# A change to a kernel

A Trainium2 kernel in raw Bass. Each change is traced through the code before it is run; then its result is given, and at the end why.

## The inputs

From the reference program:

~~~python
D_MODEL = 1024
BATCH = 1
SEQ = 256
DEPTH = 2
GRID_W = 64
CTX_LEN = 256
HEAD_DIM = 64
Q_BLOCK = 128
ROPE_THETA = 10000.0
EPS = 1e-6
N_MOD = 6
POOL_GROUPS = 4
POOL_WINDOWS = (2, 4, 8, 16)
POOL_GROUP_DIM = 64
POOL_WIDTH = POOL_GROUPS * POOL_GROUP_DIM
DIFF_HEADS = 6
DIFF_V_DIM = 2 * HEAD_DIM
DIFF_QK_WIDTH = DIFF_HEADS * 2 * HEAD_DIM
DIFF_WIDTH = DIFF_HEADS * DIFF_V_DIM
EVEN_IN_SIZES = (POOL_WIDTH, DIFF_QK_WIDTH, DIFF_QK_WIDTH, DIFF_WIDTH)
EVEN_OUT = POOL_WIDTH + DIFF_WIDTH
GQA_HEADS = 8
GQA_KV_HEADS = 2
GQA_REP = GQA_HEADS // GQA_KV_HEADS
NA_HEADS = 8
NA_WIN_ROWS = 8
NA_WIN_COLS = 16
ODD_IN_SIZES = (GQA_HEADS * HEAD_DIM, GQA_KV_HEADS * HEAD_DIM, GQA_KV_HEADS * HEAD_DIM,
                NA_HEADS * HEAD_DIM, NA_HEADS * HEAD_DIM, NA_HEADS * HEAD_DIM)
ODD_OUT = (GQA_HEADS + NA_HEADS) * HEAD_DIM
PEER_HEADS = 8
PEER_N_KEYS = 128
PEER_N_EXPERTS = PEER_N_KEYS * PEER_N_KEYS
PEER_KEY_DIM = 128
PEER_TOPK = 16
PEER_BLOCK = 128
~~~

The reference program's inputs, by name, type and shape:

~~~text
x: float32 [1, 256, 1024]
c: float32 [1, 1024]
ctx: float32 [1, 256, 1024]
c_ctx: float32 [1024]
l0_ada_w: float32 [1024, 6144]
l0_ada_b: float32 [6144]
l0_norm1: float32 [1024]
l0_norm2: float32 [1024]
l0_w_in: float32 [1024, 2560]
l0_w_out: float32 [1024, 1024]
l0_pool_w: float32 [4, 64, 64]
l0_pool_scale: float32 [256]
l0_diff_qnorm: float32 [64]
l0_diff_knorm: float32 [64]
l0_lambda_q1: float32 [64]
l0_lambda_k1: float32 [64]
l0_lambda_q2: float32 [64]
l0_lambda_k2: float32 [64]
l0_diff_subln: float32 [128]
l0_peer_wq: float32 [1024, 2048]
l0_peer_keys: float32 [8, 2, 128, 128]
l0_peer_u: float32 [16384, 1024]
l0_peer_v: float32 [16384, 1024]
l1_ada_w: float32 [1024, 6144]
l1_ada_b: float32 [6144]
l1_norm1: float32 [1024]
l1_norm2: float32 [1024]
l1_w_in: float32 [1024, 2304]
l1_w_out: float32 [1024, 1024]
l1_gqa_qnorm: float32 [64]
l1_gqa_knorm: float32 [64]
l1_na_qnorm: float32 [64]
l1_na_knorm: float32 [64]
l1_na_rpb: float32 [8, 15, 31]
l1_peer_wq: float32 [1024, 2048]
l1_peer_keys: float32 [8, 2, 128, 128]
l1_peer_u: float32 [16384, 1024]
l1_peer_v: float32 [16384, 1024]
~~~

## The kernel

This version passes the check below. Parts that the changes do not touch are left out, as marked.

~~~python
from contextlib import ExitStack
import numpy as np
import concourse.bass as bass
from concourse import mybir
F32 = mybir.dt.float32
F32R = mybir.dt.float32r
U32 = mybir.dt.uint32
ALU = mybir.AluOpType
ACT = mybir.ActivationFunctionType
AX_X = mybir.AxisListType.X
ds = bass.ds
P = 128
D = 1024
KT = D // P
NCTX, NLAT = 256, 256
NT = NCTX + NLAT
HD = 64
EPS = 1e-6
LAM_INIT = 0.2
HEADS = 8
KEYS = 128
TOPK = 16
NEG = -3.0e38
CW = 256
CHUNK = KT * CW
RAW = 4
ADA_CH = 6 * D // CW
IN_CH = (10, 9)
OUT_CH = D // CW
WQ_CH = HEADS
PEER_CH = 128
GROUPS = PEER_CH // 2
PARTS = [("ada", 0, ADA_CH), ("in", 0, IN_CH[0]), ("out", 0, OUT_CH), ("wq", 0, WQ_CH), ("peer", 0, PEER_CH),
         ("in", 1, IN_CH[1]), ("out", 1, OUT_CH), ("wq", 1, WQ_CH), ("peer", 1, PEER_CH)]
ADA_BODY = ADA_CH // 2
ADA_ROUNDS = 4 * (1 + ADA_CH // HEADS) // RAW
ADA_HEAD = ADA_CH // HEADS
N0, M0, KIND = {}, {}, []
_m = 0
for _what, _l, _k in PARTS:
    N0[_what, _l], M0[_what, _l] = len(KIND), _m
    for _j in range(_k):
        KIND.append((_what, _l, _j))
# ... lines 44 to 46 left out
N_CHUNKS = len(KIND)
N_OF_M = [n for n, k in enumerate(KIND) if k[0] != "ada"]
N_OF_ADA = [[n for n, k in enumerate(KIND) if k[:2] == ("ada", l)] for l in range(2)]
SMALL_SIZES = [("c", KT * 2), ("ada_b", 2 * 48), ("norm", 4 * KT), ("gain", 6), ("subln", 1), ("pscale", 2),
# ... lines 51 to 56 left out
SMALL_W = _at
ARENA = 18432
A_Q, A_K0, A_V0, A_U, A_YP = 0, 3072, 6144, 9216, 10240
A_K1, A_V1, A_BIAS = 2048, 4608, 7168
A_CS, A_TMP, A_POOLM = 11264, 11776, 15872
A_QJ, A_KEYS, A_REP, A_CAND, A_CREP, A_EQ = 0, 1024, 3072, 3584, 4608, 5632
A_SMALL, A_IDXG, A_IDXT = 7680, 8704, 10240
A_WCH, A_ONEHOT = 0, 11776
A_WG, A_W2, A_ACC, A_GE, A_PT = 0, 4096, 12288, 16384, 17408
A_EQ1 = 16384
A_WIDE, B_NARROW = 3, 4
N_CAND = A_WIDE * TOPK + (TOPK - A_WIDE) * B_NARROW
TL = 32
NA_COLS, GRID_W = 16, 64
TILES = {
# ... lines 72 to 74 left out
VUNITS = {
# ... lines 76 to 78 left out
UNITS, DONE = {}, {}
_post = _v = 0
for _l in range(2):
    for _c in range(IN_CH[_l]):
# ... lines 83 to 85 left out
        for _w, _j in _units:
            for _tt in range(1 if _w == "t" else 4):
                if (_w, _j) == _units[-1] and _tt == (0 if _w == "t" else 3):
                    DONE[_l, _w, _j, _tt] = ("split_used", M0["in", _l] + _c + 1)
                elif _w == "t":
                    _post += 1
# ... lines 92 to 95 left out
class Steps:
    def __init__(self, sem):
        self.sem, self.n = sem, 0
    def inc(self):
        self.n += 1
        return self.sem, 1
    def restart(self):
        self.n = 0
def backbone(nc, xT, small, stream, poolm, cs, bias, keys, out):
    with ExitStack() as ctx:
        def sb(name, shape, dt=F32):
            return ctx.enter_context(nc.sbuf_tensor(name, shape, dt))
        sems = {}
        def sem(name):
            if name not in sems:
                sems[name] = ctx.enter_context(nc.semaphore(name))
            return sems[name]
        wdram = nc.dram_tensor("gate_matrix", (P, NT // TL, KEYS, TL), F32, kind="Internal").ap()
        x = sb("x", [P, KT, NT])
        h_hi = sb("h_hi", [P, KT, NT], F32R)
        h_lo = sb("h_lo", [P, KT, NT], F32R)
        raw = sb("raw", [P, RAW, CHUNK])
        w_hi = sb("w_hi", [P, 2, CHUNK], F32R)
        w_lo = sb("w_lo", [P, 2, CHUNK], F32R)
        p_hi = sb("p_hi", [P, 4, NT], F32R)
        p_lo = sb("p_lo", [P, 4, NT], F32R)
        sm = sb("sm", [P, SMALL_W])
        mod = sb("mod", [P, 2, 48, 2])
        gainmod = sb("gainmod", [P, 4, KT, 2])
        silu_c = sb("silu_c", [P, KT, 2])
        lamv = sb("lamv", [P, 8])
        sub8 = sb("sub8", [P, 1])
        ada_row = sb("ada_row", [2, 2, CW])
        stats = sb("stats", [P, 2, 8])
        gate = sb("gate", [P, 1])
        sub_ss = sb("sub_ss", [P, 24])[:]
        sub_dev = sb("sub_dev", [P, 24])[:]
        arena_at = (nc.sbuf_base + 31) // 32 * 32
        arena = sb("arena", [P, ARENA])
        w_more = nc.alloc_sbuf_tensor_at("w_more", [P, 4, CHUNK], F32R, offset=arena_at + 4 * A_W2)
        bank = [ctx.enter_context(nc.psum_tensor(f"bank{i}", [P, 512], F32)) for i in range(8)]
        def view(at, *shape):
            n = int(np.prod(shape))
            v = arena[:, at:at + n]
            if len(shape) == 2:
                v = v.rearrange("p (a b) -> p a b", a=shape[0])
            elif len(shape) == 3:
                v = v.rearrange("p (a b c) -> p a b c", a=shape[0], b=shape[1])
            return v
        def small_of(name, a=0, b=None):
            lo, hi = SMALL[name]
            return sm[:, lo + a:(hi if b is None else lo + b)]
        ident, blockones, rotT, iota, ones = (small_of(n) for n in ("ident", "blockones", "rotT", "iota", "ones"))
        c_in = small_of("c").rearrange("p (a s) -> p a s", s=2)
        rw = [raw[:, s, :].rearrange("p (k n) -> p k n", k=KT) for s in range(RAW)]
        wsplit = [(w_hi[:, s, :], w_lo[:, s, :]) for s in range(2)]
        wsplit += [(w_more[:, 2 * s, :], w_more[:, 2 * s + 1, :]) for s in range(2)]
        wk = [tuple(w.rearrange("p (k n) -> p k n", k=KT) for w in pair) for pair in wsplit]
        tmp = [view(A_TMP + 512 * i, 512) for i in range(8)]
        sq, qg, std = tmp[0:2], tmp[2:4], tmp[4:6]
        t1, t2 = [tmp[6][:, 0:256], tmp[6][:, 256:512]], [tmp[7][:, 0:256], tmp[7][:, 256:512]]
        cos_sin = view(A_CS, 2, NLAT)
        q_of = {0: view(A_Q, 6, NT), 1: view(A_Q, 8, NLAT)}
        k_of = {0: view(A_K0, 6, NT), 1: view(A_K1, 5, NT)}
        v_of = {0: view(A_V0, 4, 768), 1: view(A_V1, 4, 640)}
        u_tok, y_pool, pool_m = view(A_U, 4, 256), view(A_YP, 2, NT), view(A_POOLM, 4, 2, 256)
        na_bias = view(A_BIAS, 16, 256)
        STREAMS = ((0, NCTX, NT), (1, 0, NCTX))
        def streams(c0):
            return [s for s in STREAMS if s[1] >= c0]
        def first_col(l, peer):
            return NCTX if l == 1 else 0
        def slot_of(m):
            for l in range(2):
                if 0 <= m - M0["peer", l] < PEER_CH:
                    return m % 2 + 2 * ((m - M0["peer", l]) // 2 % 2)
            return m % 2
        def chunk_ready(eng, n, i=0):
            eng.wait_ge(sem(f"raw_ready{n % RAW}"), i * 16 + 16 * (n // RAW + 1))
        def split_hi(act, m, i=0, per=0, rounds=None):
            chunk_ready(act, N_OF_M[m], i * (per // RAW if rounds is None else rounds))
            back = 4 if any(2 <= m - M0["peer", l] < PEER_CH for l in range(2)) else 2
            if m >= back:
                act.wait_ge(sem("split_used"), i * per + (m - back + 1))
            act.activation(wsplit[slot_of(m)][0], raw[:, N_OF_M[m] % RAW, :], ACT.Copy).then_inc(sem("hi_done"), 1)
        def split_lo(eng, m, i=0, per=0):
            eng.wait_ge(sem("hi_done"), i * per + (m + 1))
            hi, lo = wsplit[slot_of(m)]
            eng.tensor_tensor(lo, raw[:, N_OF_M[m] % RAW, :], hi, ALU.subtract).then_inc(sem(f"lo_done{m % 2}"), 1)
        def lo_ready(eng, m, i=0, per=0):
            eng.wait_ge(sem(f"lo_done{m % 2}"), i * (per // 2) + (m // 2 + 1))
        def split_ready(pe, m, i=0, per=0):
            lo_ready(pe, m, i, per)
        def mm3(pe, dst, pairs):
            last = None
            for k, ((ah, al), (bh, bl)) in enumerate(pairs):
                pe.matmul(dst, ah, bh, start=(k == 0), stop=False)
                pe.matmul(dst, al, bh, start=False, stop=False)
                last = pe.matmul(dst, ah, bl, start=False, stop=(k == len(pairs) - 1))
            return last
        def feature_tile(pe, dst, slot, col, c0, come=None):
            for k in range(KT):
                if come is not None:
                    pe.wait_ge(sem(come[0]), come[1] + k + 1)
                ah, al = (w[:, k, col:col + P] for w in wk[slot])
                pe.matmul(dst, ah, h_hi[:, k, c0:NT], start=(k == 0), stop=False)
                pe.matmul(dst, al, h_hi[:, k, c0:NT], start=False, stop=False)
                last = pe.matmul(dst, ah, h_lo[:, k, c0:NT], start=False, stop=(k == KT - 1))
            return last
        def norm_t(kt):
            return tmp[3 + kt % 3]
        def mixer_out(l, kt):
            if l == 1:
                return q_of[1][:, kt, :]
            return y_pool[:, kt, :] if kt < 2 else q_of[0][:, kt - 2, :]
        def masks(ntt):
            return [[view(at + 1024 * a, 64, TOPK)[:, 0:ntt * TOPK, :] for a in range(2)] for at in (A_EQ, A_EQ1)]
        def indices(b):
            return view(A_SMALL + 704 + 128 * b, 128).bitcast(U32).rearrange("p (t s k) -> p t s k", t=4, s=2)
        def attention_units(l):
            if l == 0:
                return [(h, c, NT if c >= NCTX else NCTX, h, (P * h,), None)
                        for h in range(6) for c in (NCTX, NCTX + P, 0, P)]
            units = [(j, c, NT, 0, (0, HD), None) for j in range(4) for c in (0, P)]
            return units + [(4 + j, P * b, NT, 1 + j, (P + P * j, P + P * j + HD), (4 * j + b, 4 * j + 2 + b))
                            for j in range(4) for b in range(2)]
        block = ctx.enter_context(nc.Block())
        @block.sync
        def _(sp):
            def raw_free(n, i=0, per=0):
                what, l, j = KIND[n - RAW]
                if what == "ada":
                    sp.wait_ge(sem("ada_used"), i * per + (ADA_CH * l + j + 1))
                else:
                    lo_ready(sp, M0[what, l] + j, i, per)
            def load(n, i=0, per=0):
                if n >= RAW:
                    raw_free(n, i, per)
                src = stream[n] if isinstance(i, int) else stream[ds(i * per + n, 1)].rearrange("a p n -> (a p) n")
                sp.dma_start(raw[:, n % RAW, :], src).then_inc(sem(f"raw_ready{n % RAW}"), 16)
            sp.dma_start(sm[:], small).then_inc(sem("small_in"), 16)
            sp.dma_start(x[:], xT).then_inc(sem("x_in"), 16)
            for n in range(RAW):
                load(n)
            sp.dma_start(view(A_CS, 2 * NLAT), cs).then_inc(sem("cs_in0"), 16)
            sp.dma_start(view(A_POOLM, 2048), poolm).then_inc(sem("poolm_in"), 16)
            with sp.Fori(0, ADA_CH // RAW - 1) as i:
                for k in range(RAW):
                    load(RAW + k, i, RAW)
            wq0 = N0["wq", 0]
            for n in range(ADA_CH, wq0 + 1):
                load(n)
            for h in range(HEADS):
                load(wq0 + (1 + ADA_HEAD) * (h + 1))
                for k in range(ADA_HEAD):
                    load(wq0 + (1 + ADA_HEAD) * h + 1 + k)
            def peer(l):
                n0 = N0["peer", l]
                tokens = NT - first_col(l, True)
                for n in range(n0 if l else n0 + 1, n0 + RAW):
                    load(n)
                with sp.Fori(0, tokens // (2 * TL)) as i:
                    for c in range(2):
                        sp.wait_ge(sem(f"w_evac{l}"), i * 16 + (4 + 8 * c + 8))
                        sp.dma_start(wdram[:, ds(i * 2 + c, 1)].rearrange("p a b c -> p (a b c)"),
                                     view(A_WCH + 4096 * c, 4096)).then_inc(sem(f"w_out{l}_{c}"), 16)
                load(n0 + RAW)
                for c in range(2):
                    sp.wait_ge(sem(f"w_out{l}_{c}"), 16 + 16 * (tokens // (2 * TL)))
                def gates(w, b):
                    ntc = tokens // TL
                    sp.dma_start(view(A_WG + 2048 * b, 16, 4 * TL)[:, 0:ntc, :],
                                 wdram[:, 0:ntc, ds(w * 4, 4), :].rearrange("p a b c -> p a (b c)"))\
                      .then_inc(sem(f"w_in{l}_{b}"), 16)
                gates(0, 0)
                gates(1, 1)
                with sp.Fori(0, GROUPS // 4 - 1) as i:
                    for half in range(2):
                        for k in range(4):
                            load(n0 + RAW + 1 + 4 * half + k, i, 8)
                        sp.wait_ge(sem(f"pm_done{l}"), i * 8 + (2 + 4 * half + 4))
                        gates(i * 2 + (2 + half), half)
                for n in range(n0 + PEER_CH - 3, n0 + PEER_CH):
                    load(n)
            peer(0)
            for n in range(N0["in", 1], N0["peer", 1]):
                load(n)
            peer(1)
            for half in range(2):
                tiles = slice(KT // 2 * half, KT // 2 * (half + 1))
                sp.wait_ge(sem("x_done"), KT + KT // 2 * (half + 1))
                sp.dma_start(out[:, tiles, :], x[:, tiles, NCTX:NT]).then_inc(sem("out_done"), 16)
            sp.wait_ge(sem("out_done"), 32)
        @block.tensor
        def _(pe):
            def ada_chunk(l, c, i, rounds):
                n = N_OF_ADA[l][c]
                row = bank[6 if c % 2 else 4][0:2, 0:CW]
                chunk_ready(pe, n, i * rounds)
                pe.wait_ge(sem(f"row_evac{l}"), i * ADA_BODY + (c + 1))
                for kt in range(KT):
                    last = pe.matmul(row, silu_c[:, kt, :], rw[n % RAW][:, kt, :], start=(kt == 0), stop=(kt == KT - 1))
                last.then_inc(sem("ada_used"), 1)
            def ada_turn(l, c, i):
                if c == 0:
                    pe.wait_ge(sem(f"mod_evac{l}"), i + 1)
                pe.wait_ge(sem(f"row_evac{l}"), i * ADA_BODY + (c + 3))
                for half in range(2):
                    last = pe.matmul(bank[7][:, 4 * c + 2 * half:4 * c + 2 * half + 2],
                                     ada_row[0:2, c % 2, half * P:half * P + P], ident[0:2, 0:2], start=True, stop=True)
                last.then_inc(sem(f"mod_turned{l}"), 1)
            def ada(l):
                pe.wait_ge(sem("silu_done"), 1)
                pe.sem_inc(sem(f"mod_turned{l}"), 2)
                with pe.Fori(0, 2) as i:
                    ada_chunk(l, 0, i, ADA_BODY // RAW)
                    for c in range(1, ADA_BODY):
                        ada_chunk(l, c, i, ADA_BODY // RAW)
                        ada_turn(l, c - 1, i)
                    ada_turn(l, ADA_BODY - 1, i)
            def norm(q):
                c0 = 0 if q < 3 else NCTX
                if q == 2:
                    pe.wait_ge(sem("x_done"), 6)
                for kt in range(KT):
                    pe.wait_ge(sem("nsq"), KT * q + kt + 1)
                    pe.matmul(bank[5][:, c0:NT], ones, sq[kt % 2][:, c0:NT], start=(kt == 0),
                              stop=(kt == KT - 1)).then_inc(sem("nsq_used"), 1)
            def project(l):
                m0 = M0["in", l]
                tiles, vunits = TILES[l], VUNITS[l]
                nt = len(tiles)
# ... lines 328 to 395 left out
                def scores(u):
                    j, qc, nk, kj, _, _ = units[u]
                    if u >= 2:
                        pe.wait_ge(sem("exp_done"), 2 * (base + u - 1))
                    for i in range(2):
                        rows = slice(HD * i, HD * i + HD)
                        pe.matmul(bank[2 * (u % 2) + i][:, 0:nk], qv[rows, j, qc:qc + P], kv[rows, kj, 0:nk],
                                  start=True, stop=True).then_inc(sem("scores_done"), 1)
                def turn(u):
                    nk = units[u][2]
                    pe.wait_ge(sem("probs_done"), base + u + 1)
                    if u >= (2 if l == 0 else 1):
                        pe.wait_ge(sem("turned_evac"), base + u - 1 if l == 0 else base + u)
                    for i in range(1 + l):
                        for kb in range(nk // P):
                            dst = bank[4 + (u % 2 if l == 0 else i)][:, kb * P:kb * P + P]
                            last = pe.transpose(dst, tmp[2 * (u % 2) + i][:, kb * P:kb * P + P], ident)
                    last.then_inc(sem("turned"), 1)
# ... lines 414 to 439 left out
            def subln():
                for h in range(6):
                    pe.wait_ge(sem("sub_diag"), h + 1)
                    if h >= 2:
                        pe.wait_ge(sem("ylo"), 2 + h - 1)
                    for qt in range(4):
                        cols = slice(P * qt, P * qt + P)
                        last = pe.matmul(bank[h % 2][:, cols], q_of[0][:, h, cols], sq[h % 2][:, cols],
                                         start=True, stop=True)
                    last.then_inc(sem("sub_turned"), 1)
            def project_out(l):
                c0 = first_col(l, True)
                for c in range(OUT_CH):
                    m = M0["out", l] + c
                    split_ready(pe, m)
                    for jj in range(2):
                        dt = 2 * c + jj
                        if dt >= 2:
                            pe.wait_ge(sem("out_evac"), KT * l + dt - 1)
                        last = feature_tile(pe, bank[2 + dt % 2][:, c0:NT], m % 2, P * jj, c0,
                                            None if dt else ("ylo", KT * l))
                        last.then_inc(sem("split_used" if jj else "out_in"), 1)
            def choose(l):
                c0 = first_col(l, True)
                tokens = NT - c0
                m0, qj = M0["wq", l], view(A_QJ, 2, NT)
                kv = view(A_KEYS, 16, KEYS)
                pe.wait_ge(sem(f"keys_in{l}"), 16)
                pe.sem_inc(sem(f"w_done{l}"), 4)
                pe.sem_inc(sem(f"sc_done{l}"), 2)
                if l == 0:
                    pe.sem_inc(sem("mod_turned1"), 2)
                with pe.Fori(0, 2) as i:
                    def query(j):
                        if j % 2 == 0:
                            split_ready(pe, m0 + j // 2, i, 4)
                        pe.wait_ge(sem(f"qj_done{l}"), i * 8 + (j + 1))
                        last = feature_tile(pe, bank[j % 2][:, 0:tokens], (m0 + j // 2) % 2, P * (j % 2), c0,
                                            ("nlo", KT * (2 * l + 1)) if j == 0 else None)
                        last.then_inc(sem("split_used" if j % 2 else f"qj_in{l}"), 1)
                    def score(j):
                        pe.wait_ge(sem(f"qj_done{l}"), i * 8 + (j + 3))
                        pe.wait_ge(sem(f"sc_free{l}"), i * 8 + (j + 1))
                        for tt in range(tokens // P):
                            last = pe.matmul(bank[2 + j % 2][:, tt * P:tt * P + P], qj[:, j % 2, tt * P:tt * P + P],
                                             kv[:, ds(i * 8 + j, 1), :].rearrange("p a b -> p (a b)"),
                                             start=True, stop=True)
                        last.then_inc(sem(f"sc_done{l}"), 1)
                    def ada_of(h):
                        for c in range(ADA_HEAD * h, ADA_HEAD * h + ADA_HEAD):
                            ada_chunk(1, c, i, ADA_ROUNDS)
                            if c:
                                ada_turn(1, c - 1, i)
# ... lines 493 to 501 left out
            def turn_choices(l):
                ntt = (NT - first_col(l, True)) // P
                idxg = view(A_IDXG, 3, 4, P)
                pe.wait_ge(sem(f"chosen{l}"), HEADS)
                for a in range(3):
                    for tt in range(ntt):
                        last = pe.transpose(bank[4 + a][:, tt * P:tt * P + P], idxg[:, a, tt, :], ident)
                    last.then_inc(sem("choices_turned"), 1)
            def build(l):
                tokens = NT - first_col(l, True)
                oh = view(A_ONEHOT, 4, 8, P)
                with pe.Fori(0, tokens // (2 * TL)) as i:
                    for b in range(16):
                        pe.wait_ge(sem(f"oh_gated{l}"), i * 16 + (b + 1))
                        pe.wait_ge(sem(f"w_evac{l}"), i * 16 + (b + 1))
                        for t in range(4):
                            last = pe.matmul(bank[4 + b % 4][:, t * P:t * P + P], oh[:, b % 4, t, :],
                                             oh[:, b % 4, 4 + t, :], start=True, stop=True)
                        last.then_inc(sem(f"w_done{l}"), 1)
            def up(l, g, i=0):
                c0 = first_col(l, True)
                m = M0["peer", l] + max(2 * g - 1, 0)
                split_ready(pe, m, i, 8)
                for a in range(2):
                    e = 2 * g + a
                    if e >= 4:
                        pe.wait_ge(sem(f"ge_done{l}"), i * 8 + (e - 3))
                    last = feature_tile(pe, bank[e % 4][:, 0:NT - c0], slot_of(m), P * a, c0)
                    last.then_inc(sem("split_used" if a else f"h_done{l}"), 1)
            def experts(l):
                c0 = first_col(l, True)
                T = NT - c0
                m0 = M0["peer", l]
                pe.wait_ge(sem(f"w_evac{l}"), 4 + T // 4)
                def down(m, g, i, mi):
                    split_ready(pe, m, mi, 8)
                    pe.wait_ge(sem(f"plo_done{l}"), i * 8 + (2 * g + 2 + 2))
                    hi, lo = wsplit[slot_of(m)]
                    for dt in range(KT):
                        pe.wait_ge(sem(f"acc_done{l}"), i * 32 + (8 * g + dt + 1))
                        cols = [slice(D * a + P * dt, D * a + P * dt + P) for a in range(2)]
                        last = mm3(pe, bank[4 + dt % 4][:, 0:T],
                                   [((hi[:, cols[a]], lo[:, cols[a]]),
                                     (p_hi[:, (2 * g + a) % 4, 0:T], p_lo[:, (2 * g + a) % 4, 0:T])) for a in range(2)])
                        last.then_inc(sem(f"v_done{l}" if dt < KT - 1 else "split_used"), 1)
# ... lines 547 to 580 left out
        def _(act):
            eps1, eps64 = small_of("eps", 0, 1), small_of("eps", 1, 2)
            def row(l, c, i):
                act.wait_ge(sem("ada_used"), i * ADA_BODY + (ADA_CH * l + c + 1))
                act.wait_ge(sem(f"mod_turned{l}"), i * ADA_BODY + (c + 1))
                act.activation(ada_row[0:2, c % 2, :], bank[6 if c % 2 else 4][0:2, 0:CW], ACT.Copy)\
                   .then_inc(sem(f"row_evac{l}"), 1)
            def deviation_all(q):
                c0, l, rstd = (0 if q < 3 else NCTX), q // 2, tmp[2]
                if q == 2:
                    act.wait_ge(sem("split_used"), M0["in", 1])
                for kt in range(KT):
                    if kt >= 2:
# ... lines 594 to 602 left out
            def norm(q):
                c0, l, part = (0 if q < 3 else NCTX), q // 2, 3 * (q % 2)
                for kt in range(KT):
                    act.wait_ge(sem("nt"), KT * q + kt + 1)
                    for s, lo, hi in streams(c0):
                        last = act.activation(h_hi[:, kt, lo:hi], norm_t(kt)[:, lo:hi], ACT.Identity,
                                              bias=mod[:, l, part * KT + kt, s:s + 1])
                    last.then_inc(sem("nhi"), 1)
            def project(l):
                tiles, vunits = TILES[l], VUNITS[l]
                nt = len(tiles)
                def deviation(j):
                    kind, _, _, lat = tiles[j]
                    g, b, c0 = 13 * l + j - l, j % 2, NCTX if lat else 0
                    act.wait_ge(sem("post_ss"), g + 1)
                    if j >= 2:
                        act.wait_ge(sem("post_done"), g - 1)
                    act.activation(std[b][:, c0:NT], bank[2 + b][:, c0:NT], ACT.Sqrt, bias=eps64 if kind == "q" else eps1,
                                   scale=1.0 if kind == "q" else 1.0 / HD).then_inc(sem("post_std"), 1)
                for c in range(IN_CH[l]):
                    split_hi(act, M0["in", l] + c + 1)
                    for what, j in UNITS[l, c]:
                        if what == "t":
# ... lines 626 to 649 left out
            def pool():
                for pr in range(2):
                    act.wait_ge(sem("pool_mean"), pr + 1)
                    act.activation(y_pool[:, pr, :], bank[6 + pr][:], ACT.Copy).then_inc(sem("pool_evac"), 1)
                for pr in range(2):
                    act.wait_ge(sem("pool_y"), pr + 1)
                    act.activation(y_pool[:, pr, :], bank[4 + pr][:], ACT.Identity,
                                   scale=small_of("pscale", pr, pr + 1)).then_inc(sem("pool_evac"), 1)
            def attention(l):
                units, base = attention_units(l), 24 * l
                act.wait_ge(sem("post_done"), 12 + 13 * l)
                def exps(u):
                    nk, st = units[u][2], stats[:, u % 2, :]
                    if u >= 2:
                        act.wait_ge(sem("turned"), base + u - 1)
                    for i in range(2):
                        act.wait_ge(sem("max_done"), 2 * (base + u) + i + 1)
                        act.activation(tmp[2 * (u % 2) + i][:, 0:nk], bank[2 * (u % 2) + i][:, 0:nk], ACT.Exp,
                                       bias=st[:, i:i + 1], accum_out=st[:, 2 + i:3 + i]).then_inc(sem("exp_done"), 1)
                def evac(u):
                    nk = units[u][2]
                    act.wait_ge(sem("turned"), base + u + 1)
                    if u >= 2:
                        act.wait_ge(sem("heads_done"), base + u - 1)
                    for i in range(1 + l):
                        wt = view(A_TMP + 2048 + 1024 * (u % 2) + 512 * i, 512)
                        last = act.activation(wt[:, 0:nk], bank[4 + (u % 2 if l == 0 else i)][:, 0:nk], ACT.Copy)
                    last.then_inc(sem("turned_evac"), 1)
                def squares(u):
                    j, qc = units[u][:2]
                    act.wait_ge(sem("heads_evac"), u + 1)
                    at = 4 * j + qc // P
                    act.activation(h_hi[:, j, qc:qc + P], q_of[0][:, j, qc:qc + P], ACT.Square,
                                   accum_out=sub_ss[:, at:at + 1]).then_inc(sem("sub_sq"), 1)
                exps(0)
                for u in range(len(units)):
                    if u + 1 < len(units):
                        exps(u + 1)
                    evac(u)
                    if l == 0 and u >= 3:
                        squares(u - 3)
                if l == 0:
                    for u in range(len(units) - 3, len(units)):
                        squares(u)
            def mixed(l):
# ... lines 695 to 698 left out
                for kt in range(KT):
                    if l == 0 and kt >= 2:
                        act.wait_ge(sem("sub_turned"), kt - 1)
                        act.activation(h_hi[:, kt, :], bank[kt % 2][:], ACT.Identity,
# ... lines 703 to 709 left out
            def project_out(l):
                for c in range(OUT_CH):
                    split_hi(act, M0["out", l] + c + 1)
                act.sem_inc(sem(f"qj_done{l}"), 2)
            def choose(l):
                tokens = NT - first_col(l, True)
                m0, qj = M0["wq", l], view(A_QJ, 2, NT)
                if l == 0:
                    act.sem_inc(sem("row_evac1"), 2)
                def exps(h, i):
                    gd = view(A_SMALL + 576 + 64 * (h % 2), 64)
                    act.wait_ge(sem(f"gd_done{l}"), i * 4 + (h + 1))
                    act.activation(gd[:, 0:tokens // P * TOPK], gd[:, 0:tokens // P * TOPK], ACT.Exp)\
                       .then_inc(sem(f"gexp_done{l}"), 1)
                if l == 1:
                    split_hi(act, m0 + 1)
                with act.Fori(0, 2) as i:
                    rounds = ADA_ROUNDS if l == 0 else 1
                    if l == 0:
                        split_hi(act, m0 + 1, i, 4, rounds)
                    for h in range(4):
                        for p in range(2):
                            j = 2 * h + p
                            if p:
                                act.wait_ge(sem("split_used"), i * 4 + (m0 + h + 1))
                            else:
                                act.wait_ge(sem(f"qj_in{l}"), i * 4 + (h + 1))
                            act.wait_ge(sem(f"sc_done{l}"), i * 8 + (j + 1))
                            act.activation(qj[:, p, 0:tokens], bank[p][:, 0:tokens], ACT.Copy)\
                               .then_inc(sem(f"qj_done{l}"), 1)
                        if l == 0:
                            for c in range(ADA_HEAD * h, ADA_HEAD * h + ADA_HEAD):
                                row(1, c, i)
                        if h < 3 or l == 1:
                            split_hi(act, m0 + h + 2, i, 4, rounds)
                        if h:
                            exps(h - 1, i)
                    exps(3, i)
            def turn_choices(l):
                tokens = NT - first_col(l, True)
                idxt = view(A_IDXT, 3, NT)
                for a in range(3):
                    act.wait_ge(sem("choices_turned"), 3 * l + a + 1)
                    act.activation(idxt[:, a, 0:tokens], bank[4 + a][:, 0:tokens], ACT.Copy)\
                       .then_inc(sem("choices_evac"), 1)
                if l == 0:
                    split_hi(act, M0["peer", l] + 1)
            def build(l):
                tokens = NT - first_col(l, True)
                act.sem_inc(sem(f"w_evac{l}"), 4)
                for c in range(2):
                    act.sem_inc(sem(f"w_out{l}_{c}"), 16)
                with act.Fori(0, tokens // (2 * TL)) as i:
                    for b in range(16):
                        c = b // 8
                        if b % 8 == 0:
                            act.wait_ge(sem(f"w_out{l}_{c}"), i * 16 + 16)
                        act.wait_ge(sem(f"w_done{l}"), i * 16 + (b + 1 + 4))
                        piece = view(A_WCH + 4096 * c, KEYS, TL)[:, :, 4 * (b % 8):4 * (b % 8) + 4]
                        act.activation(piece.rearrange("p n t -> p t n"),
                                       bank[4 + b % 4][:].rearrange("p (t n) -> p t n", t=4), ACT.Copy)\
                           .then_inc(sem(f"w_evac{l}"), 1)
            def experts(l):
                T = NT - first_col(l, True)
                m0 = M0["peer", l]
                ge, pt = view(A_GE, 2, NT), view(A_PT, 2, NT)
                def gelu(e, i):
                    if e % 2:
                        act.wait_ge(sem("split_used"), i * 8 + (m0 + max(e - 2, 0) + 1))
                    else:
                        act.wait_ge(sem(f"h_done{l}"), i * 4 + (e // 2 + 1))
                    act.wait_ge(sem(f"pm_done{l}"), i * 8 + (e + 1))
                    act.activation(ge[:, e % 2, 0:T], bank[e % 4][:, 0:T], ACT.Gelu).then_inc(sem(f"ge_done{l}"), 1)
                    act.wait_ge(sem(f"pm_done{l}"), i * 8 + (e + 3))
                    act.wait_ge(sem("split_used"), i * 8 + (m0 - 1 + 2 * (e // 2)))
                    act.activation(p_hi[:, e % 4, 0:T], pt[:, e % 2, 0:T], ACT.Copy).then_inc(sem(f"phi_done{l}"), 1)
                def step(g, i):
                    if not (isinstance(i, int) and g > 1):
                        split_hi(act, m0 + 4 + 2 * g, i, 8)
                    gelu(2 * g + 2, i)
                    if not (isinstance(i, int) and g > 1):
                        split_hi(act, m0 + 5 + 2 * g, i, 8)
                    gelu(2 * g + 3, i)
                gelu(0, 0)
                for c in range(2):
                    act.wait_ge(sem(f"w_out{l}_{c}"), 16 + 16 * (T // (2 * TL)))
                split_hi(act, m0 + 2)
                gelu(1, 0)
                split_hi(act, m0 + 3)
                with act.Fori(0, GROUPS // 4 - 1) as i:
                    for g in range(4):
                        step(g, i)
                for g in range(3):
                    step(g, GROUPS // 4 - 1)
                if l == 0:
                    split_hi(act, M0["in", 1])
            act.wait_ge(sem("small_in"), 16)
            act.activation(silu_c[:], c_in, ACT.Silu).then_inc(sem("silu_done"), 1)
            act.wait_ge(sem("lam_dot"), 1)
            act.activation(lamv[:, 2:4], bank[6][:, 0:2], ACT.Exp).then_inc(sem("lam_exp"), 1)
            act.wait_ge(sem("x_in"), 16)
            deviation_all(0)
            act.sem_inc(sem("row_evac0"), 2)
            with act.Fori(0, 2) as i:
                for c in range(ADA_BODY):
                    row(0, c, i)
            split_hi(act, 0)
            for l in range(2):
                if l:
                    deviation_all(2)
                norm(2 * l)
                project(l)
                if l == 0:
                    pool()
                attention(l)
                mixed(l)
                project_out(l)
                deviation_all(2 * l + 1)
                norm(2 * l + 1)
                choose(l)
                turn_choices(l)
# ... lines 831 to 833 left out
        def _(dve):
            st = Steps(sem("dve_step"))
            def settle():
                dve.wait_ge(st.sem, st.n)
            def modulation(l, i):
                n = 2 * ADA_BODY
                dve.wait_ge(sem(f"mod_turned{l}"), i * ADA_BODY + (ADA_BODY + 2))
                adab = small_of("ada_b", 48 * l, 48 * l + 48)[:, ds(i * n, n)]
                dve.tensor_tensor(mod[:, l, ds(i * n, n), :], bank[7][:, 0:2 * n].rearrange("p (j s) -> p j s", s=2),
                                  adab.rearrange("p (j s) -> p j s", s=1).broadcast_to([P, n, 2]),
                                  ALU.add).then_inc(sem(f"mod_evac{l}"), 1)
            def gains(l):
                dve.wait_ge(sem(f"mod_evac{l}"), 3)
                for w in range(2):
                    g = small_of("norm", KT * (2 * l + w), KT * (2 * l + w) + KT)
                    g = g.rearrange("p (j s) -> p j s", s=1).broadcast_to([P, KT, 2])
                    part = 3 * w + 1
                    dve.scalar_tensor_tensor(gainmod[:, 2 * l + w], mod[:, l, part * KT:part * KT + KT, :], 1.0, g,
                                             ALU.add, ALU.mult).then_inc(*st.inc())
                settle()
            def inverse_deviation(q):
                c0, rstd = (0 if q < 3 else NCTX), tmp[2]
                dve.wait_ge(sem("nstd"), q + 1)
                dve.reciprocal(rstd[:, c0:NT], rstd[:, c0:NT]).then_inc(*st.inc())
                settle()
            def norm(q):
                c0, l, part, rstd = (0 if q < 3 else NCTX), q // 2, 3 * (q % 2), tmp[2]
                def low(kt):
                    dve.wait_ge(sem("nhi"), KT * q + kt + 1)
                    for s, lo, hi in streams(c0):
                        last = dve.scalar_tensor_tensor(h_lo[:, kt, lo:hi], norm_t(kt)[:, lo:hi],
                                                        mod[:, l, part * KT + kt, s:s + 1], h_hi[:, kt, lo:hi],
                                                        ALU.add, ALU.subtract)
                    last.then_inc(sem("nlo"), 1)
# ... lines 868 to 877 left out
            def project(l):
# ... lines 879 to 881 left out
                def finish(j):
# ... lines 883 to 885 left out
                    dst = (q_of if kind == "q" else k_of)[l][:, slot, :]
                    dlat = dst[:, 0:NLAT] if lat and l == 1 else dst[:, NCTX:NT]
                    dve.wait_ge(sem("post_std"), g + 1)
                    dve.reciprocal(std[b][:, c0:NT], std[b][:, c0:NT]).then_inc(*st.inc())
# ... lines 890 to 904 left out
                for c in range(IN_CH[l]):
                    split_lo(dve, M0["in", l] + c + 1)
                    for j in (2 * c, 2 * c + 1):
                        if j < nt and j:
                            finish(j - 1)
                    if vunits[0][0] == c:
# ... lines 911 to 919 left out
                def maxima(u):
                    nk, bj, stt = units[u][2], units[u][5], stats[:, u % 2, :]
                    for i in range(2):
                        dve.wait_ge(sem("scores_done"), 2 * (base + u) + i + 1)
                        s = bank[2 * (u % 2) + i]
                        if bj is not None:
                            dve.tensor_tensor(s[:, NCTX:NT], s[:, NCTX:NT], na_bias[:, bj[i], :],
                                              ALU.add).then_inc(*st.inc())
                            settle()
                        dve.tensor_reduce(stt[:, i:i + 1], s[:, 0:nk], AX_X, ALU.max, negate=True)\
                           .then_inc(sem("max_done"), 1)
# ... lines 931 to 946 left out
                def heads(u):
                    j, qc = units[u][:2]
                    dve.wait_ge(sem("heads_done"), base + u + 1)
                    dve.tensor_copy(q_of[l][:, j, qc:qc + P], bank[6 + u % 2][:, 0:P]).then_inc(sem("heads_evac"), 1)
# ... lines 951 to 959 left out
            def mixed(l):
                c0 = first_col(l, True)
                def low(kt):
                    dve.wait_ge(sem("yhi"), KT * l + kt + 1)
                    if l == 0 and kt >= 2:
                        last = dve.scalar_tensor_tensor(h_lo[:, kt, :], bank[kt % 2][:], sub8[:, 0:1], h_hi[:, kt, :],
                                                        ALU.mult, ALU.subtract)
                    else:
                        last = dve.tensor_tensor(h_lo[:, kt, c0:NT], mixer_out(l, kt), h_hi[:, kt, c0:NT], ALU.subtract)
                    last.then_inc(sem("ylo"), 1)
                if l == 0:
# ... lines 971 to 986 left out
                    low(7)
                    return
                for kt in range(KT):
                    low(kt)
            def residual(src, l, part, dt, c0):
                for s, lo, hi in streams(c0):
                    last = dve.scalar_tensor_tensor(x[:, dt, lo:hi], src(lo, hi),
                                                    mod[:, l, part * KT + dt, s:s + 1], x[:, dt, lo:hi], ALU.mult, ALU.add)
                return last
            def project_out(l):
                c0 = first_col(l, True)
                for c in range(OUT_CH):
                    if c + 1 < OUT_CH:
                        split_lo(dve, M0["out", l] + c + 1)
                    for dt in (2 * c, 2 * c + 1):
                        if dt % 2:
                            dve.wait_ge(sem("split_used"), M0["out", l] + c + 1)
                        else:
                            dve.wait_ge(sem("out_in"), 4 * l + c + 1)
                        residual(lambda lo, hi: bank[2 + dt % 2][:, lo:hi], l, 2, dt, c0).then_inc(sem("out_evac"), 1)
            def choose(l):
                tokens = NT - first_col(l, True)
                ntt = tokens // P
                m0 = M0["wq", l]
                rep, cand, crep = view(A_REP, 4, KEYS), view(A_CAND, 4, N_CAND), view(A_CREP, 4, N_CAND)
# ... lines 1012 to 1101 left out
            def build(l):
                tokens = NT - first_col(l, True)
                idxt, oh = view(A_IDXT, 3, NT), view(A_ONEHOT, 4, 8, P)
                dve.wait_ge(sem("choices_evac"), 3 * (l + 1))
                with dve.Fori(0, tokens // (2 * TL)) as i:
                    for b in range(16):
                        dve.wait_ge(sem(f"w_done{l}"), i * 16 + (b + 1))
                        at = idxt[:, 0:2, ds(i * (2 * TL) + 4 * b, 4)].rearrange("p s (t n) -> p s t n", n=1)
                        dve.tensor_tensor(oh[:, b % 4].rearrange("p (s t) n -> p s t n", s=2),
                                          iota.rearrange("p (s t n) -> p s t n", s=1, t=1).broadcast_to([P, 2, 4, P]),
                                          at.broadcast_to([P, 2, 4, P]), ALU.is_equal).then_inc(sem(f"onehots{l}"), 1)
                dve.wait_ge(sem(f"w_done{l}"), 4 + tokens // 4)
            def experts(l):
                c0 = first_col(l, True)
                T = NT - c0
# ... lines 1117 to 1119 left out
                def add(g, i, dts, m):
                    for dt in dts:
                        if dt < KT - 1:
                            dve.wait_ge(sem(f"v_done{l}"), i * 28 + (7 * g + dt + 1))
                        else:
                            dve.wait_ge(sem("split_used"), i * 8 + (m + 1))
                        dve.tensor_tensor(acc[:, dt, 0:T], acc[:, dt, 0:T], bank[4 + dt % 4][:, 0:T],
                                          ALU.add).then_inc(done, 1)
                def step(g, i):
                    if not (isinstance(i, int) and g > 1):
                        split_lo(dve, m0 + 4 + 2 * g, i, 8)
                    dve.wait_ge(done, i * 32 + (8 * g + 4))
                    add(g, i, range(KT), m0 + 2 + 2 * g)
# ... lines 1133 to 1179 left out
        def _(pool):
            def load_keys(l):
                pool.wait_ge(sem("ylo"), KT * (l + 1))
                pool.dma_start(view(A_KEYS, 2048), keys[l]).then_inc(sem(f"keys_in{l}"), 16)
# ... lines 1184 to 1205 left out
            def build(l):
                tokens = NT - first_col(l, True)
                idxt, oh = view(A_IDXT, 3, NT), view(A_ONEHOT, 4, 8, P)
                with pool.Fori(0, tokens // (2 * TL)) as i:
                    for b in range(16):
                        pool.wait_ge(sem(f"onehots{l}"), i * 16 + (b + 1))
                        second = oh[:, b % 4, 4:8, :]
                        gates = idxt[:, 2, ds(i * (2 * TL) + 4 * b, 4)].rearrange("p (t n) -> p t n", n=1)
                        pool.tensor_tensor(second, second, gates.broadcast_to([P, 4, P]),
                                           ALU.mult).then_inc(sem(f"oh_gated{l}"), 1)
                if l == 0:
                    split_lo(pool, M0["peer", l] + 1)
            def experts(l):
                T = NT - first_col(l, True)
# ... lines 1220 to 1253 left out
            experts(0)
            pool.wait_ge(sem("split_used"), M0["in", 1])
            pool.dma_start(view(A_CS, 2 * NLAT), cs).then_inc(sem("cs_in1"), 16)
            pool.dma_start(view(A_BIAS, 4096), bias).then_inc(sem("bias_in"), 16)
# ... lines 1258 to 1291 left out
def chunks_of(w):
    n = w.shape[1] // CW
    return w.reshape(KT, P, n, CW).transpose(2, 1, 0, 3).reshape(n, P, CHUNK)
def pair_heads(w, axis):
    order = np.concatenate([np.arange(h * HD, h * HD + HD) for j in range(4) for h in (j, j + 4)])
    return np.take(w, order, axis)
# ... lines 1298 to 1301 left out
    for what, l, _ in PARTS:
# ... lines 1303 to 1363 left out
def kernel(**inputs):
    import concourse.bacc as bacc
    from concourse.bass_utils import run_bass_kernel_spmd
    arrays = {k: np.ascontiguousarray(v) for k, v in lay_out(inputs).items()}
    nc = bacc.Bacc("TRN2", target_bir_lowering=False, num_devices=1)
    args = {k: nc.dram_tensor(k, v.shape, F32, kind="ExternalInput").ap() for k, v in arrays.items()}
    out = nc.dram_tensor("y", (P, KT, NLAT), F32, kind="ExternalOutput").ap()
    backbone(nc, **args, out=out)
    r = run_bass_kernel_spmd(nc, [arrays], core_ids=[0])
    y = r.results[0]["y"]
    return np.ascontiguousarray(y.transpose(2, 1, 0)).reshape(1, NLAT, D)
~~~

## The check

Each version is built for the chip and then run in the instruction-level simulator with its race detector on. The run must end, and the outputs must be finite and agree with the reference within bounds. A version can fail by a data race, a semaphore race, a deadlock, NaN or inf, wrong values, a read of memory that it has not written, or a refusal by the build. The simulator fills memory that was never written with NaN and refuses most reads of bytes that still belong to an earlier tile. The race detector takes semaphore waits and drains, with what follows from them, as order. Queue order serves between TensorE's matmuls and transposes, except in the row-tile case below; on another engine it does not order a compute instruction's write after an earlier compute instruction's read, whatever the distance. It also counts as data races, when nothing orders them, two engines on one PSUM bank and 32-partition quadrant, reads included; two matmuls from different row tiles of one tiling mode into one bank and quadrant; and two Pool instructions in which different Q7 cores both read or both write the same 16 partitions, the cores being counted from each operand's start partition. A wait on an engine's compute instruction covers its earlier compute instructions. Most reads of SBUF or PSUM bytes last written under another tensor's name are refused, padding included.

## Change 1, to the kernel above

~~~diff
--- before.py
+++ after.py
@@ -149,7 +149,7 @@
         c_in = small_of("c").rearrange("p (a s) -> p a s", s=2)
         rw = [raw[:, s, :].rearrange("p (k n) -> p k n", k=KT) for s in range(RAW)]
         wsplit = [(w_hi[:, s, :], w_lo[:, s, :]) for s in range(2)]
-        wsplit += [(w_more[:, 2 * s, :], w_more[:, 2 * s + 1, :]) for s in range(2)]
+        wsplit += [(w_more[:, 2 * s, :], w_more[:, 2 * s + 1, :]) for s in (1, 0)]
         wk = [tuple(w.rearrange("p (k n) -> p k n", k=KT) for w in pair) for pair in wsplit]
         tmp = [view(A_TMP + 512 * i, 512) for i in range(8)]
         sq, qg, std = tmp[0:2], tmp[2:4], tmp[4:6]
@@ -254,21 +254,31 @@
                 tokens = NT - first_col(l, True)
                 for n in range(n0 if l else n0 + 1, n0 + RAW):
                     load(n)
-                with sp.Fori(0, tokens // (2 * TL)) as i:
-                    for c in range(2):
-                        sp.wait_ge(sem(f"w_evac{l}"), i * 16 + (4 + 8 * c + 8))
-                        sp.dma_start(wdram[:, ds(i * 2 + c, 1)].rearrange("p a b c -> p (a b c)"),
-                                     view(A_WCH + 4096 * c, 4096)).then_inc(sem(f"w_out{l}_{c}"), 16)
-                load(n0 + RAW)
-                for c in range(2):
-                    sp.wait_ge(sem(f"w_out{l}_{c}"), 16 + 16 * (tokens // (2 * TL)))
+                def piece_out(c, i):
+                    sp.wait_ge(sem(f"w_evac{l}"), i * 16 + (4 + 8 * c + 8))
+                    sp.dma_start(wdram[:, ds(i * 2 + c, 1)].rearrange("p a b c -> p (a b c)"),
+                                 view(A_WCH + 4096 * c, 4096)).then_inc(sem(f"w_out{l}_{c}"), 16)
                 def gates(w, b):
                     ntc = tokens // TL
                     sp.dma_start(view(A_WG + 2048 * b, 16, 4 * TL)[:, 0:ntc, :],
                                  wdram[:, 0:ntc, ds(w * 4, 4), :].rearrange("p a b c -> p a (b c)"))\
                       .then_inc(sem(f"w_in{l}_{b}"), 16)
+                rounds = tokens // (2 * TL)
+                with sp.Fori(0, rounds - 1) as i:
+                    for c in range(2):
+                        piece_out(c, i)
+                load(n0 + RAW)
+                piece_out(0, rounds - 1)
+                last, held = wdram[:, 2 * rounds - 1], view(A_WCH + 4096, KEYS, TL)
+                sp.wait_ge(sem(f"w_evac{l}"), 16 * rounds + 4)
+                sp.dma_start(last[:, 0:8], held[:, 0:8, :]).then_inc(sem(f"w_head{l}"), 16)
+                sp.wait_ge(sem(f"w_head{l}"), 16)
+                sp.wait_ge(sem(f"w_out{l}_0"), 16 * rounds + 16)
+                sp.wait_ge(sem(f"w_out{l}_1"), 16 * rounds)
                 gates(0, 0)
+                sp.dma_start(last[:, 8:KEYS], held[:, 8:KEYS, :]).then_inc(sem(f"w_out{l}_1"), 16)
                 gates(1, 1)
+                sp.wait_ge(sem(f"w_out{l}_1"), 16 * rounds + 16)
                 with sp.Fori(0, GROUPS // 4 - 1) as i:
                     for half in range(2):
                         for k in range(4):
@@ -791,10 +801,11 @@
                         split_hi(act, m0 + 5 + 2 * g, i, 8)
                     gelu(2 * g + 3, i)
                 gelu(0, 0)
+                split_hi(act, m0 + 2)
+                gelu(1, 0)
+                act.wait_ge(sem(f"w_head{l}"), 16)
                 for c in range(2):
                     act.wait_ge(sem(f"w_out{l}_{c}"), 16 + 16 * (T // (2 * TL)))
-                split_hi(act, m0 + 2)
-                gelu(1, 0)
                 split_hi(act, m0 + 3)
                 with act.Fori(0, GROUPS // 4 - 1) as i:
                     for g in range(4):
~~~

### Trace

1. The hunks, in order.
 - `wsplit += ... for s in (1, 0)`: list entry 2 becomes `w_more` parts 2 and 3, and entry 3 becomes parts 0 and 1. `wk` follows.
 - SP `peer`: the last trip of the piece loop is peeled. `load(n0 + RAW)` moves before it. The last piece of c = 1 goes out as keys 0..7 (new semaphore `w_head{l}`) and keys 8..127 (`w_out{l}_1`), with `gates(0, 0)` between. The wait for the full `w_out{l}_1` now follows `gates(1, 1)`.
 - ACT `experts`: `split_hi(act, m0 + 2)` and `gelu(1, 0)` move above the `w_out` waits, and a `w_head` wait is added.

2. Addresses, in words of the arena. `w_more` sits at `A_W2` = 4096 with four parts of 2048: part 0 is 4096..6144, part 1 is 6144..8192, part 2 is 8192..10240, part 3 is 10240..12288. `A_WCH` = 0, so piece 0 is 0..4096 and piece 1 is 4096..8192. `A_WG` has two halves, 0..2048 and 2048..4096. One key of `held` is TL = 32 words, so the head is 4096..4352 and the tail 4352..8192.

3. Semaphore counts, l = 0: tokens = 512, rounds = 8. `w_out0_1` gets 16 from ACT, 7 × 16 from the loop (128 = 16·rounds), then 16 from the tail (144). SP's wait for 128 before `gates(0, 0)` therefore covers all earlier pieces. ACT's build waits reach i = 7 at 128, which the seven loop trips satisfy. For l = 1, rounds = 4: 64, then 80, equal to ACT's `16 + 16 * (T // (2 * TL))`. Each DMA has a full multiple of 16. `w_evac` for the last piece: trip rounds-1, c = 1 gives 16·(rounds-1) + 20 = 16·rounds + 4, as written. The counts agree.

4. Could the moved `load(n0 + RAW)` deadlock? It waits for `lo_done` of chunk m0. For l = 0 the hi split of m0 comes in ACT's `choose` (h = 2, i = 1: wq m0 + 8, the peer m0). For l = 1 the same part reaches it before build. Its lo part lies in a left-out part of `choose`; nothing printed makes it depend on the last piece. No cycle is visible.

5. Do the early gates read DRAM that has not arrived? `gates(0, 0)` reads keys 0..3 and `gates(1, 1)` keys 4..7 of every token piece. The head writes keys 0..7 of the last piece, and SP waits `w_head` at 16 first. Both `w_out` semaphores cover the other pieces. The next `gates(2, ...)` comes after `w_out{l}_1` at 16·rounds + 16. The DMA page of the Trainium skill says that a dependent DMA must wait on the first one's full completion increment, and that happens here. The gate tiles at 0..4096 overlap piece 0 only, whose `w_out{l}_0` is full. That closes the SP side.

6. Which slot does m0 + 2 use? Question: does the early split write the region the tail is still reading? The hand count of M0 (parts other than ada): in0 10, out0 4, wq0 8, so `M0["peer", 0]` = 22. Then 128 peer chunks bring 150 for in1, 159 for out1, 163 for wq1, 171 for peer1. The increment of `_m` is in the omitted lines 44 to 46, but `N_OF_M` numbers exactly the chunks that are not ada, and m indexes it.

7. l = 0: m = 24, `slot_of` = 24 % 2 + 2·(2 // 2 % 2) = 2. Entry 2 is now parts 2 and 3, 8192..12288, clear of piece 1 at 4096..8192. Part 3 overlaps `idxt` (10240..11776) and the one-hot base (11776..12288). Those are read by DVE, Pool and PE in build. PE's last matmuls precede `w_done`, ACT's build waits that count on every step, and ACT's split follows; hi goes to part 2, lo follows `hi_done`. The idxt readers precede `w_done` through `onehots` and `oh_gated`. Then m = 25 is slot 3, parts 0 and 1, and it stays below the `w_out0_1` wait for 144. So layer 0 is ordered, and the swap serves its purpose there.

8. l = 1: m0 = 171 is odd. m0 + 2 = 173 gives 173 % 2 + 2·((173 - 171) // 2 % 2) = 1 + 2 = 3. m0 + 3 = 174 gives 0 + 2·(3 // 2 % 2) = 2. The parity is exchanged: the early split uses slot 3, which after the swap is parts 0 and 1. `act.activation(wsplit[slot_of(m)][0], ...)` therefore writes words 4096..6144. The tail DMA reads `held[:, 8:KEYS, :]`, 4352..8192. The overlap is 4352..6144 on all partitions.

9. What orders that ACT write after the tail's read? Its own waits are `chunk_ready` for chunk n0 + 2, loaded at the start of `peer`, and `split_used` >= 173 - 4 + 1 = 170, which belongs to earlier chunks. Ahead of it on ACT stands `gelu(0, 0)`: `h_done1` >= 1 from PE, whose operands do not touch the tail, `pm_done1` >= 1, then `pm_done1` >= 3. The maker of `pm_done` is left out. Its first product can need at most the gate tiles. Those it needs, of key 0, come from `gates(0, 0)`, issued before the tail. The only increment for the tail is `w_out1_1` to 80. ACT's wait for 80 now stands after the split, and SP's own wait for it gates only what SP issues later.

10. Could issue order save it? The tail is put on SP's queue after `gates(0, 0)`, so even the finish of that gate load says nothing of the tail. The DMA page of the Trainium skill states that completion is not FIFO per issuing engine. No wait closes the pair: a DMA read of 4352..8192 and an ACT write of 4096..6144. The lo split, to part 1 at 6144..8192, follows only `hi_done` and has the same gap.

11. Other places: `w_head1` at 16 on ACT is met before the late splits; PSUM banks are untouched; operands keep their dtypes. Both DMA patterns split keys on a contiguous inner run of each partition, so they are legal.

12. Weighing. Layer 0 is clean; layer 1 carries an unordered read and write of SBUF, present on every schedule because the odd m0 is fixed. Nothing earlier fails by the printed lines: counts agree and early gates read landed keys. If timing went badly the values of the gates for the last 32 tokens could also be wrong, or the tail could read bytes under the name `w_more`, but the unordered pair itself is certain. The forecast is a data race between the second layer's tail DMA and the split of chunk 173.

Verdict before the run: it fails with a data race (chance of passing: 4 in 100).

### Result

The version failed with a data race.

~~~text
RaceCondition: Single-core race (core 0)
WRITE(w_more_49) without proper synchronization with prior op READ(arena) that updates w_out1_1 to 80, but this WRITE only waited on w_out1_1 >= 64. The prior op is SDMA packets on HWDGE queue of SP (qSPDynamicHW) engines 0,1,2,3,4,5,6,7,8,9,10,11,12,13,14,15 (#286 on engine 0).
Prior Instruction I-456 :  SP DMACopy out=[dt.float32@gate_matrix_set+28928:[[65536, 128], [1, 3840]]] in=[dt.float32@arena_set+4352:[[18432, 128], [1, 3840]]] queue=qSPDynamicHW mode=Copy oob_is_err=True cce_op=AluOpType.bypass single_packet=False ant_dge_precooked=True  update:S[w_out1_1]+=16
Current Instruction I-8353 : ACT Activation wait:S[split_used]>=170 out=[dt.float32r@w_more_49_set:[[8192, 128], [1, 2048]]] in=[dt.float32@raw_set+2048:[[8192, 128], [1, 2048]], 0, 1, 0] func=ActivationFunctionType.Copy  update:S[hi_done]++1
~~~

## Trying a fix

Step 8 found it: chunk 173 takes slot 3, now parts 0 and 1. ACT's I-8353 writes `w_more` there, waiting `split_used` >= 170, while SP's tail I-456 (arena+4352, `w_out1_1` to 80) still reads. `slot_of` must give m0 + 2 slot 2 in both layers.

~~~diff
--- before.py
+++ after.py
@@ -168,6 +168,7 @@
         def slot_of(m):
             for l in range(2):
-                if 0 <= m - M0["peer", l] < PEER_CH:
-                    return m % 2 + 2 * ((m - M0["peer", l]) // 2 % 2)
+                k = m - M0["peer", l]
+                if 0 <= k < PEER_CH:
+                    return 2 + k % 2 if k // 2 % 2 else m % 2
             return m % 2
         def chunk_ready(eng, n, i=0):
~~~

Chunk 173 now goes to parts 2 and 3, words 8192..12288, clear of the tail; chunk 174 takes parts 0 and 1 behind ACT's wait for 80. Layer 0 keeps its slots, slots 0 and 1 keep `m % 2`, and reuse stays four chunks apart, so the `split_used` counts hold. The remaining risk is a left-out line that assumes slot parity, or a reader of 8192..12288 in layer 1 that the early failure hid. Chance of passing: 90 in 100.

The patched version passed the check.

The run confirms that no race remains under the checker; the patched version was not run on a chip. The patch cures the fault: in layer 1 the early split no longer shares words with the tail, and no wait was added. The peeled piece, the split tail and the early `split_hi(act, m0 + 2)` all stay. The feared parity assumption and hidden reader in left-out lines did not show.

## Why change 1 failed

The deciding rule comes from the DMA page of the Trainium skill: only the full completion increment shows that a DMA is done, and completion is not FIFO per issuing engine. Before the change, both full `w_out` waits stood ahead of `split_hi(act, m0 + 2)` on ACT. The change moved the split above them, and the swapped list gave chunk 173 the words that the tail reads, with no wait between the two. On a chip the DMA could therefore send overwritten gates to DRAM; this was not run.

The trace in hindsight. Steps 8 and 9 decided it, and both hold: the odd base picks the slot, and no wait orders the write after the read. Step 9 rested on the left-out producer of `pm_done`, and the result settles that doubt: it carries no order after the tail. Step 4 rested on left-out parts of `choose` for the lo split of chunk m0. The remark in step 10 on the lo split of chunk 173 also rests on left-out lines, since its caller is not printed, and the message does not report it. The layer 0 ordering in step 7 is supported by the patched version, whose layer 0 slots are unchanged, for the checker only. The corrupted gates in step 12 are a possible consequence of the same overlap and were not observed.

To carry over. When a buffer table is reordered so that an early write avoids a pending DMA read, compute the slot index for every layer, because a base of odd parity can select the other entry.
